# A change to a kernel

A Trainium2 kernel in raw Bass. Each change is traced through the code before it is run; then its result is given, and at the end why.

## The inputs

From the reference program:

~~~python
D_MODEL = 1024
BATCH = 1
SEQ = 256
DEPTH = 4
CHUNK = 64
N_MIXERS = 3
HEAD_DIM = 64
N_HEADS = D_MODEL // HEAD_DIM
D_FF = -(-8 * D_MODEL // (3 * 256)) * 256
RMS_EPS = 1e-6
ROPE_THETA = 10000.0
RW_DECAY_LORA = max(32, int(round(1.8 * D_MODEL ** 0.5 / 32)) * 32)
RW_AAA_LORA = max(32, int(round(1.8 * D_MODEL ** 0.5 / 32)) * 32)
RW_MV_LORA = max(32, int(round(1.3 * D_MODEL ** 0.5 / 32)) * 32)
RW_GATE_LORA = max(32, int(round(0.6 * D_MODEL ** 0.8 / 32)) * 32)
RW_GN_EPS = HEAD_DIM * 1e-5
SB_QBLOCK = 128
DS_TOPK_MAX = 256
DS_IDX_HEADS = 8
DS_IDX_DIM = 64
DS_QBLOCK = CHUNK
DS_IN_WIDTH = 3 * D_MODEL + DS_IDX_HEADS * DS_IDX_DIM + DS_IDX_DIM + DS_IDX_HEADS
N_RWKV = (DEPTH + 2) // 3
N_SB = (DEPTH + 1) // 3
N_DSA = DEPTH // 3
DEPTH_2 = 2
GRID_W = 64
CTX_LEN = 256
EPS = 1e-6
N_MOD = 9
D_FF_2 = 2816
CONV_A_W = 256
CONV_A_K = 3
SGU_W = 256
SGU_GROUPS = 4
SGU_GROUP_W = SGU_W // SGU_GROUPS
CHUNK_2 = 128
DA_HEADS = 4
DA_HEAD_DIM = 64
CONF_W = 256
def setup_inputs(seed=0):
    out = dict(first_inputs(seed))
    for name, value in second_inputs(seed + 1).items():
        if name != "x":
            out[name + "_2"] = value
    return out
def setup_inputs(seed=0):
    import zlib
    import numpy as np
    out = dict(_drawn_inputs(seed))
    spreads = {}
    factors = {'norm_mix': 3.098,
     'norm_ffn': 3.861,
     'rw_w1': 8.0,
     'rw_w2': 8.0,
     'rw_a0': 3.478,
     'rw_v0': 8.0,
     'rw_v1': 3.573,
     'rw_v2': 3.525,
     'rw_k_k': 5.325,
     'rw_k_a': 3.224,
     'rw_ln_w': 7.197,
     'rw_ln_b': 7.513,
     'ds_q_norm': 8.0,
     'ds_k_norm': 8.0,
     'norm_g_2': 4.588,
     'sgu_b_2': 56.1,
     'lam_p_2': 3.077,
     'subln_g_2': 200.0,
     'conf_db_2': 64.0,
     'conf_ln_g_2': 200.0,
     'conf_ln_b_2': 200.0,
     'final_g_2': 23.686}
    for name, (base, spread) in spreads.items():
        noise = np.random.default_rng([zlib.crc32(name.encode()), seed]).standard_normal(out[name].shape)
        drawn = base * np.exp(spread * noise) if base else spread * noise
        out[name] = jnp.asarray(drawn.astype(out[name].dtype))
    for name, factor in factors.items():
        out[name] = (out[name] * factor).astype(out[name].dtype)
    return out
~~~

## The kernel

This version passes the check below. Parts that the changes do not touch are left out, as marked.

~~~python
from contextlib import ExitStack, contextmanager
import numpy as np
import concourse.bass as bass
import concourse.mybir as mybir
F32 = mybir.dt.float32
F32R = mybir.dt.float32r
ACT = mybir.ActivationFunctionType
ALU = mybir.AluOpType
AX_X = mybir.AxisListType.X
P = 128
S = 256
TT = S // P
D = 1024
C = D // P
H = 16
DH = 64
# ... lines 17 to 19 left out
CHUNK = 64
NCH = S // CHUNK
# ... lines 22 to 30 left out
RING = 4
KPAN = 8
D2 = 2
N_MOD = 9
# ... lines 35 to 49 left out
class Counts:
# ... lines 51 to 57 left out
    def after(self, eng, sem, n=1):
        have = self.at(eng, sem) + n
        self.start(eng, sem, have)
        if (sem, name_of(eng)) in self.turns:
            i, per = self.turns[sem, name_of(eng)]
            assert have > 0
            return i * per + have
        return have if have > 0 else None
    @contextmanager
    def repeat(self, eng, n, per):
        with eng.Fori(0, n) as i:
            at = {sem: self.at(eng, sem) for sem in per}
            for sem, k in per.items():
                self.turns[sem, name_of(eng)] = (i, k)
            yield i
        for sem, k in per.items():
            assert self.at(eng, sem) == at[sem] + k
            self.start(eng, sem, at[sem] + n * k)
            del self.turns[sem, name_of(eng)]
class Projection:
    def __init__(self, name, steps, panels, tokens_out=False, direct=False):
        self.name, self.steps, self.panels = name, steps, panels
        self.tokens_out = tokens_out
        self.width = S if tokens_out else P
        self.direct = direct
        self.pps = len(panels)
        self.tiles = TT if tokens_out else 1 + max(p[4] for p in panels)
        self.body = RING // self.tiles
        self.n_panels = steps * self.pps
        self.n_tiles = 0 if direct else steps * self.tiles
# ... lines 88 to 93 left out
def constants():
# ... lines 95 to 100 left out
    half = DH // 2
# ... lines 102 to 136 left out
    at, cols, n = {}, [], 0
    for name, a in parts.items():
        a = np.asarray(a, np.float32)
        at[name] = (n, a.shape[1])
# ... lines 141 to 144 left out
    rows, at, n = [], {}, 0
# ... lines 146 to 148 left out
        at[name] = n
# ... lines 150 to 153 left out
    rows, at, n = [], {}, 0
    for name, k in (("conv_a_w_2", CA_K * D2), ("conf_dw_2", CF_K * D2), ("conf_db_2", D2),
                    ("conf_ln_g_2", D2), ("conf_ln_b_2", D2)):
        at[name] = n
        rows.append((name, n, k))
        n += k
    return rows, at, n
# ... lines 161 to 166 stand in the diff
            off = place[0] if at is None else at
            t = nc.alloc_sbuf_tensor_at(name, [P, cols], dt, offset=off)
            if at is None:
                place[0] += -(-cols * 4 // 64) * 64
            return t
        def sem(name):
            return ctx.enter_context(nc.semaphore(name))
# ... lines 174 to 191 stand in the diff
        eps = sb("eps", 2)
        STD = sb("STD", S)
# ... lines 194 to 199 stand in the diff
            w_at.append(place[0])
            W.append(sb(f"W{i}", C * S))
        HH = sb("HH", FC * S, F32R, at=w_at[0])
# ... lines 203 to 209 stand in the diff
        lwa2 = sb("lwa2", D)
        lg2 = sb("lg2", D)
        lgv2 = sb("lgv2", D)
        BRH, BRL = sb("BRH", 10 * S, F32R, at=l_at), sb("BRL", 10 * S, F32R, at=l_at + 10 * S * 4)
        assert place[0] <= nc.sbuf_usable_end, (place[0], nc.sbuf_usable_end)
        bank = [ctx.enter_context(nc.psum_tensor(f"bank{i}", [P, 512], F32)) for i in range(8)]
# ... lines 216 to 222 stand in the diff
            return VEC_v[:, :, VAT[name] + row:VAT[name] + row + 1].to_broadcast([P, C, S])
        counts = Counts()
        after, repeat = counts.after, counts.repeat
        const_landed = sem("const_landed")
        rows_landed = sem("rows_landed")
# ... lines 228 to 233 stand in the diff
        bank_free = sem("bank_free")
        operand_ready = sem("operand_ready")
        consts_set = sem("consts_set")
        vec_turned = sem("vec_turned")
        vec_ready = sem("vec_ready")
        x_turned = sem("x_turned")
# ... lines 240 to 245 stand in the diff
        silu_ready = sem("silu_ready")
        hidden_ready = sem("hidden_ready")
        dve_step = sem("dve_step")
# ... lines 249 to 262 left out
        direct_used = sem("direct_used")
# ... lines 264 to 298 left out
        hi_part = sem("hi_part")
# ... lines 300 to 327 left out
        AH_v, AL_v = v3(AH, AW), v3(AL)
# ... lines 329 to 334 left out
        order = []
        def plan(g):
            g.p0 = sum(x.n_panels for x in order)
            g.t0 = sum(x.n_tiles for x in order)
            order.append(g)
            G[g.name] = g
# ... lines 341 to 354 stand in the diff
                    plan(dense(f"sb.{n}", a["sb_w_qkv"][0], j * D, D, A, tokens_out=n == "v"))
                plan(dense("sb.out", a["sb_w_out"][0], 0, D, OUT))
            else:
                plan(dense("ds.q", a["ds_w_in"][0], 0, D, A))
                plan(dense("ds.qi", a["ds_w_in"][0], 3 * D, IDX_H * DH, A))
                plan(dense("ds.k", a["ds_w_in"][0], D, D, A))
                plan(dense("ds.v", a["ds_w_in"][0], 2 * D, D, A, tokens_out=True))
# ... lines 362 to 389 left out
        NORM_AFTER = {n: (X, True) for n in ("ffn0.down", "ffn1.down", "ffn2.down", "f21x.down")}
        NORM_AFTER |= {n: (CTX, True) for n in ("f10c.down", "f11c.down")}
        NORM_AFTER |= {n: (X, False) for n in ("f20c.down", "mix1c.v")}
        SPLIT_AFTER = {"rw0.out": "ffn0", "sb.out": "ffn1", "ds.out": "ffn2", "rw3.out": "ffn3", "ffn3.down": "f10x",
                       "f10x.down": "f10c", "mix0c.o": "f20c", "mix0x.o": "f20x", "f20x.down": "f11x",
                       "f11x.down": "f11c", "mix1x.o": "f21x"}
        def steps_of(eng, g, per, step, peel=False, last_straight=False):
            full = g.steps // g.body
            first = 1 if peel or any(counts.at(eng, x) < 0 for x in per) else 0
            last = full - (1 if last_straight else 0)
            for s in range(first * g.body):
                step(s, s % g.body)
            if last - first > 1:
# ... lines 403 to 405 left out
                begin = last * g.body
            else:
                begin = first * g.body
            for s in range(begin, g.steps):
                step(s, s % g.body)
        def load_panel(sp, g, s, slot, k=0):
# ... lines 412 to 430 stand in the diff
            behind_direct = at > 0 and order[at - 1].direct
            def step(s, j):
# ... lines 433 to 439 stand in the diff
                            sp.wait_ge(lo_ready, n)
                    load_panel(sp, g, s, slot, k)
            steps_of(sp, g, {lo_ready: g.body * g.pps}, step, peel=behind_direct)
        def pool_panels(pool, name):
            g = G[name]
            def step(s, j):
                for k, (_, _, _, nk, _, _) in enumerate(g.panels):
# ... lines 447 to 449 left out
                    pool.tensor_tensor(wlo[slot][:, 0:n], raw[slot][:, 0:n], whi[slot][:, 0:n],
                                                   ALU.subtract).then_inc(lo_ready, 1)
            steps_of(pool, g, {hi_ready: g.body * g.pps}, step)
        def act_round(act, g, q):
            slot, n = (g.p0 + q) % RING, g.panels[q % g.pps][3] * g.width
            act.wait_ge(raw_landed[slot], after(act, raw_landed[slot], 16))
            act.activation(whi[slot][:, 0:n], raw[slot][:, 0:n], ACT.Copy).then_inc(hi_ready, 1)
        def act_panels(act, name, work=None, by_hand=False, then=None):
            g = G[name]
            x_next, own = NORM_AFTER.get(name, (None, False))
            split_for = SPLIT_AFTER.get(name)
            at = order.index(g)
            following = order[at + 1] if at + 1 < len(order) else None
            def step(s, j):
                for k in range(g.pps):
                    act.wait_ge(panels_done, after(act, panels_done))
                    if work:
                        work(s, j, k)
                    q = j * g.pps + k + RING
                    if isinstance(s, int) and s * g.pps + k + RING >= g.n_panels:
                        if following and not following.direct:
                            act_round(act, following, s * g.pps + k + RING - g.n_panels)
                    else:
                        act_round(act, g, q)
# ... lines 474 to 483 stand in the diff
                    act_squares(act, x_next, s if own else min(C, squared[0] + 2))
            if by_hand:
                return lambda s: step(s, s % g.body)
            n = g.body * g.pps
            per = {panels_done: n, **{r: 16 * n // RING for r in raw_landed}}
            if work:
                per |= work.per
            if then:
                per |= then.per
# ... lines 493 to 509 stand in the diff
            if f.shift is None:
                return
            m = f.shift.unsqueeze(2)
# ... lines 513 to 534 stand in the diff
            if not split_for:
                dve_tiles(dve, name, take_residual(dve, x, gate))
                return
            tile = dve_tiles(dve, name, take_residual(dve, x, gate), by_hand=True)
            own = FFN[split_for].after_own
            for s in range(g.steps):
# ... lines 541 to 550 stand in the diff
        def act_squares(act, x, until):
            for c in range(squared[0], until):
                o = slice(c * S, (c + 1) * S)
                act.activation(W[8][:, o], x[:, o], ACT.Square).then_inc(squares_ready, 1)
            squared[0] = max(squared[0], until)
        def pe_panels(pe, name, fills=1, by_hand=False, chunked=False, chunk_ready=operand_ready, after_first=None):
            g = G[name]
            known = [0]
            if not chunked:
                pe.wait_ge(operand_ready, after(pe, operand_ready, fills))
# ... lines 561 to 564 left out
            def tokens_step(s, j):
                for k, (_, _, k0, nk, _, (oh, ol)) in enumerate(g.panels):
                    slot = (g.p0 + j * g.pps + k) % RING
                    pe.wait_ge(lo_ready, after(pe, lo_ready))
                    for tt in range(TT):
                        if k == 0:
                            free_bank()
                        ps = bank[(g.t0 + j * g.tiles + tt) % RING][:, 0:g.width]
# ... lines 573 to 578 left out
                    mm.then_inc(panels_done, 1)
            def step(s, j):
# ... lines 581 to 583 left out
                for k, (_, _, k0, nk, tile, (oh, ol)) in enumerate(g.panels):
                    slot = (g.p0 + j * g.pps + k) % RING
                    ps = bank[(g.t0 + j * g.tiles + tile) % RING]
                    if tile not in started:
                        free_bank()
                    pe.wait_ge(lo_ready, after(pe, lo_ready))
# ... lines 590 to 599 left out
                    mm.then_inc(panels_done, 1)
# ... lines 601 to 606 left out
        def dve_tiles(dve, name, take, per=None, by_hand=False):
            g = G[name]
            def step(s, j):
                dve.wait_ge(panels_done, after(dve, panels_done, g.pps))
# ... lines 611 to 615 left out
        def take_copy(dve, dst, scale=None):
            def take(s, j, banks):
# ... lines 618 to 620 left out
                else:
                    dve.tensor_scalar(o, banks[0][:, 0:S], scale, None, ALU.mult).then_inc(bank_free, 1)
            return take
        def take_tokens(dve, dst):
            def take(s, j, banks):
                for tt in range(TT):
                    dve.tensor_copy(dst[:, tt, bass.ds(s * S, S)], banks[tt][:, 0:S]).then_inc(bank_free, 1)
            return take
        def take_residual(dve, x, gate=None):
            def take(s, j, banks):
                o = x[:, bass.ds(s * S, S)]
                if gate is None:
                    dve.tensor_tensor(o, o, banks[0][:, 0:S], ALU.add).then_inc(bank_free, 1)
                else:
                    dve.scalar_tensor_tensor(o, banks[0][:, 0:S], gate[:, bass.ds(s, 1)], o,
                                                          ALU.mult, ALU.add).then_inc(bank_free, 1)
            return take
        def split(dve, src, dst=None):
            hi, lo = dst or A
            n = src.shape[1] // S
            src = src[:, :].rearrange("p (c t) -> p c t", t=S)
            dve.tensor_copy(hi[:, 0:n], src).then_inc(dve_step, 1)
            dve.wait_ge(dve_step, after(dve, dve_step))
            dve.tensor_tensor(lo[:, 0:n], src, hi[:, 0:n], ALU.subtract).then_inc(operand_ready, 1)
            dve.wait_ge(operand_ready, after(dve, operand_ready))
        def act_norm(act, x, h=None, shift=None):
# ... lines 647 to 649 left out
            act.activation(STD[:, :], bank[4][:, 0:S], ACT.Sqrt, bias=eps[:, 0:1], scale=1.0 / D).then_inc(std_ready, 1)
            if h is None:
                return
            for c in range(C):
                o, i = AH_v[:, c, 0:S], h[:, c * S:(c + 1) * S]
                act.wait_ge(h_ready, after(act, h_ready))
                if shift:
                    act.activation(o, i, ACT.Identity, bias=shift(c)).then_inc(hi_part, 1)
                else:
                    act.activation(o, i, ACT.Copy).then_inc(hi_part, 1)
# ... lines 660 to 664 left out
        def dve_norm(dve, x, gain, h, shift=None, to_operand=True):
# ... lines 666 to 668 left out
            def rest(c):
                o = slice(c * S, (c + 1) * S)
                dve.wait_ge(h_ready, after(dve, h_ready))
                dve.wait_ge(hi_part, after(dve, hi_part))
# ... lines 673 to 676 left out
                op.then_inc(operand_ready, 1)
# ... lines 678 to 684 left out
            if to_operand:
                rest(C - 2)
                rest(C - 1)
                dve.wait_ge(operand_ready, after(dve, operand_ready, C))
# ... lines 689 to 693 left out
        FFN = {}
# ... lines 695 to 699 left out
        def act_ffn(act, name):
# ... lines 701 to 703 left out
            def gate(s, j, k):
                if k == 0 and isinstance(s, int) and s == 0:
                    act.wait_ge(sums_ready, after(act, sums_ready))
                    act.activation(STD[:, :], bank[4][:, 0:S], ACT.Sqrt, bias=eps[:, 0:1], scale=1.0 / D).then_inc(std_ready, 1)
# ... lines 708 to 714 left out
                    op.then_inc(silu_ready, 1)
            gate.per = {gate_ready: 2}
# ... lines 717 to 724 stand in the diff
        def pe_ffn_down(pe, name, by_hand=False):
            return pe_panels(pe, f"{name}.down", chunked=True, chunk_ready=hidden_ready, by_hand=by_hand)
        def dve_ffn(dve, name):
            f = FFN[name]
            dve_low_parts(dve, name, C)
            low_made[0] = 0
            dve.wait_ge(operand_ready, after(dve, operand_ready, C))
# ... lines 732 to 736 left out
            def step(s, j):
                banks = [bank[(g.t0 + j * g.tiles + t) % RING] for t in range(g.tiles)]
                b = j % 2
                dve.wait_ge(panels_done, after(dve, panels_done))
# ... lines 741 to 743 left out
                dve.wait_ge(panels_done, after(dve, panels_done))
# ... lines 745 to 758 left out
                dve.tensor_tensor(HL[:, o], hidden, HH[:, o], ALU.subtract).then_inc(hidden_ready, 1)
# ... lines 760 to 763 left out
        def pe_heads(pe, mat, src, chunks=C, first=4):
# ... lines 765 to 776 left out
        def act_inverse_root(act, t):
            act.activation(t, t, ACT.Ln).then_inc(act_step, 1)
            act.wait_ge(act_step, after(act, act_step))
            act.activation(t, t, ACT.Exp, scale=-0.5).then_inc(root_ready, 1)
        RW_H, RW_D, RW_XA, RW_XB, RW_R, RW_K, RW_A, RW_CUM, RW_G = W[0], W[1], W[2], CTX, W[3], W[4], W[6], W[7], W[8]
        RW_Q, RW_P, RW_B, RW_C, RW_Y, RW_BONUS = W[3], W[0], W[1], W[4], W[6], W[2]
        lora_wa, lora_g, lora_gv = silu[0], silu[1], hid
        WEND = sb("WEND", C * NCH)
        Q4 = 512
        N_, GBQ, GCP, GCQ = (CTX[:, k * Q4:(k + 1) * Q4] for k in range(4))
        L_, VT, BT, CT = (W[7][:, k * Q4:(k + 1) * Q4] for k in range(4))
        work = [sb(f"scan{k}", Q4, at=a_at + k * Q4 * 4) for k in range(7)]
        IY, IX, IT, LOFF, RHS, SOL, STATE = (t[:, :] for t in work)
        KK_MIN = 1e-24
        HALF = [slice(h * Q4 // 2, (h + 1) * Q4 // 2) for h in range(2)]
        INV_BANKS = [(bank[0], bank[1], bank[2]), (bank[3], bank[4], bank[6])]
# ... lines 793 to 799 stand in the diff
        def rw_values(layer):
            return VF if layer == 0 else W[5]
        def lora_parts(layer):
            parts = [("w", RW_XB, lw1, L_W), ("a", RW_XB, la1, L_A)]
# ... lines 804 to 849 left out
        def act_lora(act, part, j):
# ... lines 851 to 862 left out
            dst = {"w": RW_CUM, "a": RW_A, "v": RW_XA, "g": RW_G}[name]
# ... lines 864 to 872 left out
        def act_rwkv(act, layer):
# ... lines 874 to 886 left out
            act.activation(RW_CUM[:, :], RW_XB[:, :], ACT.Exp, scale=-DECAY).then_inc(exp_ready, 1)
            act.activation(RW_XB[:, :], RW_XB[:, :], ACT.Exp, scale=DECAY).then_inc(exp_ready, 1)
            act_ada_rows(act, bank[0], ADA_FIRST)
            act_ada_place(act, layer // 3, bank[0], 0, ADA_FIRST)
            for ch in range(NCH):
                for k, t in enumerate((VT, BT, CT)):
                    act.wait_ge(turned_ready, after(act, turned_ready))
                    act.activation(t, bank[5 + k % 2][:, :], ACT.Copy).then_inc(turned_taken, 1)
                act.wait_ge(rhs_ready, after(act, rhs_ready))
                act.activation(RHS, bank[3][:, :], ACT.Copy).then_inc(rhs_taken, 1)
                for lv in range(1, 6):
                    for h, banks in zip(HALF, INV_BANKS):
                        act.wait_ge(inv_half, after(act, inv_half))
                        act.activation(IT[:, h], banks[0][:, h], ACT.Copy).then_inc(inv_half_taken, 1)
                act_ada_rows(act, ADA_BANK, 4)
                for h, banks in zip(HALF, INV_BANKS):
                    act.wait_ge(sol_ready, after(act, sol_ready))
                    act.activation(SOL[:, h], banks[0][:, h], ACT.Copy, scale=-1.0).then_inc(sol_taken, 1)
                act_ada_place(act, layer // 3, ADA_BANK, ADA_FIRST + 4 * ch, 4)
            out_panels = G[f"rw{layer}.out"]
            for slot in range(RING):
                counts.start(act, raw_landed[slot], 16 * out_panels.p0 // RING)
                act_round(act, out_panels, slot)
# ... lines 910 to 922 stand in the diff
            for k in range(ADA_N // P):
                mm = pe.transpose(ps[:, k * P:k * P + n], ada_tok[0:n, k * P:(k + 1) * P], const("ident")[0:n, 0:n])
            mm.then_inc(ada_turned, 1)
        def act_ada_rows(act, ps, groups):
            act.wait_ge(direct_used, after(act, direct_used, RING * groups))
            act.activation(ada_tok[0:32 * groups, :], ps[0:32 * groups, :], ACT.Copy).then_inc(ada_rows, 1)
        def act_ada_place(act, l, ps, first, groups):
            act.wait_ge(ada_turned, after(act, ada_turned))
            k = ADA_N // P
            o = both[l][:, first * k * 2:(first + groups) * k * 2].rearrange("p (g k s) -> p g k s", k=k, s=2)
            for g in range(groups):
                op = act.activation(o[:, g], ps[:, :].rearrange("p (k m) -> p k m", k=k)[:, :, 32 * g:32 * g + 2], ACT.Copy)
            op.then_inc(ada_ready, 1)
        def pe_ada_start(pe, layer):
# ... lines 937 to 945 stand in the diff
            halves = [[(c, slice(DH * hh, DH * hh + DH)) for c in range(C // 2 * h, C // 2 * (h + 1)) for hh in range(2)]
                      for h in range(2)]
            heads = halves[0] + halves[1]
            visits = [0]
# ... lines 950 to 960 stand in the diff
            for ch in range(NCH):
                def tok(t, c, r):
                    return t[r, c * S + ch * CHUNK:c * S + (ch + 1) * CHUNK]
                def sq(t, c, r):
                    return t[r, c * DH:(c + 1) * DH]
                for k, (l, r_) in enumerate(((RW_B, RW_P), (RW_P, RW_B), (RW_C, RW_P), (RW_B, RW_Q), (RW_C, RW_Q))):
# ... lines 967 to 1044 left out
        def dve_scan(dve, layer):
# ... lines 1046 to 1053 left out
            for ch in range(NCH):
                for k, (dst, mask) in enumerate(((N_, "before"), (L_, "below"), (GCP, "before"), (GBQ, "upto"), (GCQ, "upto"))):
                    dve.wait_ge(gram_ready, after(dve, gram_ready))
                    masked(dst, bank[k][:, :], mask).then_inc(gram_taken, 1)
# ... lines 1058 to 1067 left out
                for lv in range(1, 6):
                    for h, banks in zip(HALF, INV_BANKS):
                        dve.wait_ge(inv_off, after(dve, inv_off))
                        last = dve.tensor_tensor(IY[:, h], IY[:, h], banks[1][:, h], ALU.subtract)
                        if lv < 5:
                            dve.tensor_tensor(IX[:, h], IX[:, h], banks[2][:, h], ALU.subtract)
                            last = masked(LOFF[:, h], L_[:, h], f"lower{lv + 1}")
                        last.then_inc(inv_taken, 1)
                        dve.wait_ge(inv_taken, after(dve, inv_taken))
                for k, h in enumerate(HALF):
# ... lines 1078 to 1083 left out
                    src = STATE_BANKS[k][:, h]
                    if ch:
                        dve.tensor_tensor(STATE[:, h], STATE[:, h], src, ALU.add).then_inc(dve_step, 1)
                        dve.wait_ge(dve_step, after(dve, dve_step))
                        src = STATE[:, h]
                    dve.tensor_tensor(STATE[:, h].rearrange("p (c t) -> p c t", t=DH), src.rearrange("p (c t) -> p c t", t=DH),
                                      wend[:, cs, ch:ch + 1].to_broadcast([P, C // 2, DH]), ALU.mult).then_inc(state_ready, 1)
# ... lines 1091 to 1093 left out
        def dve_rwkv(dve, layer):
# ... lines 1095 to 1099 left out
            dve.tensor_tensor(d[:, :, 1:S], h[:, :, 0:S - 1], h[:, :, 1:S], ALU.subtract).then_inc(dve_step, 1)
# ... lines 1101 to 1133 left out
            if layer:
                dve.wait_ge(lora_mid, after(dve, lora_mid))
                dve.wait_ge(lora_taken, after(dve, lora_taken, 8))
                dve.tensor_tensor(RW_D[:, :], VF[:, :], V[:, :], ALU.subtract).then_inc(dve_step, 1)
# ... lines 1138 to 1142 left out
            dve.tensor_tensor(v3(kk), v3(RW_K), vec_b("rw_k_k", j), ALU.mult).then_inc(dve_step, 1)
# ... lines 1144 to 1147 left out
            dve.scalar_tensor_tensor(v3(t), v3(RW_A), -1.0, vec_b("rw_k_a", j), ALU.add, ALU.mult).then_inc(dve_step, 1)
            dve.wait_ge(dve_step, after(dve, dve_step))
            dve.scalar_tensor_tensor(RW_K[:, :], t[:, :], 1.0, RW_K[:, :], ALU.add, ALU.mult).then_inc(dve_step, 1)
            dve.wait_ge(dve_step, after(dve, dve_step))
            dve_heads(dve, lambda s, ps: dve.tensor_scalar(t[:, s], ps, KK_MIN, None, ALU.max)).then_inc(head_taken, 1)
# ... lines 1153 to 1161 left out
            dve.tensor_tensor(v3(b), v3(b), vec_b("rw_r_k", j), ALU.mult).then_inc(head_in, 1)
# ... lines 1163 to 1180 left out
            dve_heads(dve, lambda s, ps: dve.scalar_tensor_tensor(
                yc[:, s], ps, -1.0 / DH, y[:, s], ALU.mult, ALU.add)).then_inc(dve_step, 1)
# ... lines 1183 to 1208 left out
        SB_N = SB_AT[TT]
# ... lines 1210 to 1214 left out
        SB_BANK = (4, 5, 2, 3)
# ... lines 1216 to 1296 left out
        def dve_sb(dve, layer):
# ... lines 1298 to 1301 left out
            def masked(hd):
                b = hd % 4
                dve.wait_ge(exps_ready, after(dve, exps_ready))
                ps = bank[SB_BANK[b]][:, 0:SB_N]
# ... lines 1306 to 1362 left out
        def pe_ds(pe):
# ... lines 1364 to 1376 left out
            def index(hd):
                r, c = head_rows(hd)
                if hd >= 2:
                    pe.wait_ge(idx_act, after(pe, idx_act))
                for qt in range(TT):
                    mm = pe.matmul(bank[4 + hd % 2][:, qt * S:(qt + 1) * S],
                                   DS_QI[r, c * S + qt * P:c * S + (qt + 1) * P], DS_QI[r, 4 * S:5 * S],
                                   start=True, stop=True)
                mm.then_inc(idx_ready, 1)
# ... lines 1386 to 1441 left out
        def act_ds(act):
# ... lines 1443 to 1448 left out
            def index(n):
                act.wait_ge(idx_ready, after(act, idx_ready))
                if n >= 2:
                    act.wait_ge(idx_taken, after(act, idx_taken))
                act.activation(IDX[n % 2], bank[4 + n % 2][:, :], ACT.Relu).then_inc(idx_act, 1)
# ... lines 1454 to 1474 left out
            def turned(hd):
# ... lines 1476 to 1478 left out
                act.activation(DS_PT[hd % 2], bank[6 + hd % 2][:, :], ACT.Copy).then_inc(att_turned_taken, 1)
# ... lines 1480 to 1487 left out
        def dve_ds(dve, layer):
# ... lines 1489 to 1513 left out
            def mean_squares():
                dve_heads(dve, lambda s, ps: dve.tensor_scalar(DS_T[:, s], ps, 1.0 / DH, EPS, ALU.mult, ALU.add)).then_inc(head_taken, 1)
# ... lines 1516 to 1523 left out
            def index(hd):
                dve.wait_ge(idx_act, after(dve, idx_act))
                for qt in range(TT):
                    o = SC[:, qt * S:(qt + 1) * S]
                    op = dve.scalar_tensor_tensor(o, IDX[hd % 2][:, qt * S:(qt + 1) * S],
                                                  WI[:, qt * IDX_H + hd:qt * IDX_H + hd + 1], o, ALU.mult, ALU.add)
                op.then_inc(idx_taken, 1)
                dve.wait_ge(idx_taken, after(dve, idx_taken))
# ... lines 1532 to 1541 left out
            dve.wait_ge(bank_free, tiles_of("ds.k"))
# ... lines 1543 to 1578 left out
            def logits(hd):
# ... lines 1580 to 1584 left out
                dve.scalar_tensor_tensor(l, bank[4 + hd % 2][:, :], DH ** -0.5, SEL, ALU.mult, ALU.add).then_inc(dve_step, 1)
# ... lines 1586 to 1634 left out
        def sp_setup(sp):
# ... lines 1636 to 1638 left out
            for name, at, k in VEC_ROWS:
                sp.dma_start(ROWS[at:at + k, 0:D], table_view(name)).then_inc(rows_landed, 16)
# ... lines 1641 to 1649 left out
        def pe_turn_in(pe, src, quarters=((0, 0), (1, 1), (2, 2), (3, 3))):
# ... lines 1651 to 1656 left out
        def pe_setup(pe):
# ... lines 1658 to 1666 left out
            pe.transpose(bank[5][:, 2 * NV2:2 * NV2 + 12], ROWS3[0:12, :], const("ident")[0:12, 0:12]).then_inc(vec_turned, 1)
            pe.wait_ge(consts_set, after(pe, consts_set))
        def dve_turn_in(dve, dst, quarters=((0, 0), (1, 1), (2, 2), (3, 3))):
            for k, b in quarters:
                dve.wait_ge(x_turned, after(dve, x_turned))
                dve.tensor_copy(dst[:, k * 2 * S:(k + 1) * 2 * S], bank[b][:, :]).then_inc(x_ready, 1)
                dve.wait_ge(x_ready, after(dve, x_ready))
        def dve_setup(dve):
            dve.memset(eps[:, 0:1], EPS)
            dve.memset(cond[:, :], 0.0)
            dve.memset(ones[:, :], 1.0).then_inc(consts_set, 1)
# ... lines 1678 to 1684 stand in the diff
            dve.tensor_copy(VEC3[:, :], bank[5][:, 2 * NV2:2 * NV2 + 12]).then_inc(vec_ready, 1)
            dve.wait_ge(vec_ready, after(dve, vec_ready))
        def act_input(act):
            act.wait_ge(consts_set, after(act, consts_set))
            act.wait_ge(vec_ready, after(act, vec_ready, 2))
            act.wait_ge(x_ready, after(act, x_ready, 4))
        def pe_turn_out(pe, src):
            pe.wait_ge(turn_in, after(pe, turn_in))
            for k in range(4):
                tt, half = k // 2, k % 2
# ... lines 1695 to 1703 left out
        def sp_out(sp):
            for tt in range(TT):
                sp.wait_ge(out_ready, after(sp, out_ready, 2))
                sp.dma_start(out[0, tt * P:(tt + 1) * P, :], OUTROWS[:, tt * D:(tt + 1) * D]).then_inc(out_landed, 16)
# ... lines 1708 to 1730 left out
        def dve_lambda_out(dve, l):
            dve.wait_ge(lam_exp, after(dve, lam_exp))
            dve.tensor_tensor(LAM[:, 4:5], LAM[:, 1:2], LAM[:, 0:1], ALU.subtract).then_inc(dve_step, 1)
            dve.wait_ge(dve_step, after(dve, dve_step))
            dve.tensor_scalar(LAM[:, 5:6], LAM[:, 4:5], -lam_init[l], None, ALU.add).then_inc(dve_step, 1)
            dve.wait_ge(dve_step, after(dve, dve_step))
        def dve_modulation(dve, l):
            dve.wait_ge(ada_ready, (1 + NCH) * (l + 1))
            b4 = both[l][:, :].rearrange("p (n c s) -> p n c s", c=C, s=2)
            row = VAT["b_ada_2"] + l * N_MOD
            bias = VEC_v[:, :, row:row + N_MOD].rearrange("p c n -> p n c")
            for k, s in enumerate("xc"):
                m = MOD[l, s]
                dve.tensor_tensor(m.rearrange("p (n c) -> p n c", c=C), b4[:, :, :, k], bias, ALU.add).then_inc(dve_step, 1)
                dve.wait_ge(dve_step, after(dve, dve_step))
                for n in range(3):
                    g = VAT["norm_g_2"] + 3 * l + n
                    dve.scalar_tensor_tensor(
                        GAIN[l, s][:, n * C:(n + 1) * C], m[:, (3 * n + 1) * C:(3 * n + 2) * C], 1.0,
                        VEC_v[:, :, g], ALU.add, ALU.mult).then_inc(dve_step, 1)
# ... lines 1751 to 1759 left out
        def gain(l, s, n):
            return lambda c: GAIN[l, s][:, n * C + c:n * C + c + 1]
        def norm_ffn_gain(layer):
            return lambda c: vec("norm_ffn", layer, c)
        for layer in range(DEPTH):
# ... lines 1765 to 1832 left out
        def pe_total(pe, src, chunks=2):
# ... lines 1834 to 1837 left out
        def dve_layer_norm(dve, t):
# ... lines 1839 to 1847 left out
            def variance():
                dve.wait_ge(head_sums, after(dve, head_sums))
                dve.tensor_scalar(LN_STD, bank[4][:, 0:S], 1.0 / CF_W, EPS, ALU.mult, ALU.add).then_inc(head_taken, 1)
# ... lines 1851 to 1892 left out
        def act_diff(act, s):
# ... lines 1894 to 1902 left out
            def copied(u):
# ... lines 1904 to 1906 left out
                act.activation(DAT[u % 2][:, 0:nk], bank[6][:, 0:nk], ACT.Copy).then_inc(da_copied, 1)
# ... lines 1908 to 2372 left out
    table, at = constants()
# ... lines 2374 to 2381 left out
~~~

## The check

Each version is built for the chip and then run in the instruction-level simulator with its race detector on. The run must end, and the outputs must be finite and agree with the reference within bounds. A version can fail by a data race, a semaphore race, a deadlock, NaN or inf, wrong values, a read of memory that it has not written, or a refusal by the build. The simulator fills memory that was never written with NaN and refuses most reads of bytes that still belong to an earlier tile.

## Change 1, to the kernel above

~~~diff
--- before.py
+++ after.py
@@ -161,6 +161,11 @@
 def build(nc, a, out, CONST_AT):
     VEC_ROWS, VAT, NV = vector_rows()
     VEC2_ROWS, V2AT, NV2 = vector_rows_256()
+    ADA_N = 512
+    ADA_ROWS = D // RING
+    ADA_GROUPS = N_MOD * D // ADA_N
+    ADA_FIRST = ADA_GROUPS - 4 * NCH
+    ADA_SETS = 3
     with ExitStack() as ctx:
         place = [-(-nc.sbuf_base // 64) * 64]
         def sb(name, cols, dt=F32, at=None):
@@ -174,18 +179,19 @@
         def v3(t, n=S):
             return t[:, :].rearrange("p (c t) -> p c t", t=n)
         SLOT = KPAN * P
-        AW = S + 4
+        AW = S + 64
         raw = [sb(f"raw{i}", SLOT) for i in range(RING)]
         whi = [sb(f"whi{i}", SLOT, F32R) for i in range(RING)]
         wlo = [sb(f"wlo{i}", SLOT, F32R) for i in range(RING)]
+        ada_raw = [sb(f"ada_raw{i}", SLOT, at=place[0] - (2 * RING - i) * SLOT * 4) for i in range(2 * RING)]
         X = sb("X", C * S)
         CTX = sb("CTX", C * S)
         place[0] += 192
         a_at = place[0]
         AH, AL = sb("AH", C * AW, F32R), sb("AL", C * S, F32R)
+        VEC = sb("VEC", C * AW, at=a_at)
         place[0] += 64
         cst = sb("cst", sum(n for _, n in CONST_AT.values()))
-        VEC = sb("VEC", C * NV)
         VEC2 = sb("VEC2", 2 * NV2)
         VEC3 = sb("VEC3", 12)
         ones = sb("ones", P)
@@ -194,6 +200,7 @@
         RSTD = sb("RSTD", S)
         silu = [sb(f"silu{i}", S) for i in range(2)]
         hid = sb("hid", S)
+        place[0] += (64 - place[0]) % 256
         w_at = []
         W = []
         for i in range(9):
@@ -203,7 +210,7 @@
         HL = sb("HL", FC * S, F32R, at=w_at[0] + FC * S * 4)
         OUTH = sb("OUTH", C * S, F32R, at=w_at[7])
         OUTL = sb("OUTL", C * S, F32R, at=w_at[8])
-        SQSUM, SQ, SQLAST = (sb(f"sq{k}", S, at=w_at[5] + (C // 2 + k) * S * 4) for k in range(3))
+        SQSUM, SQLAST = (sb(f"sq{k}", S, at=w_at[5] + (C // 2 + k) * S * 4) for k in range(2))
         VF = sb("VF", C * S)
         l_at = place[0]
         lw1, la1, lg1, lv1 = sb("lw1", C * L_W), sb("la1", C * L_A), sb("lg1", C * L_G), sb("lv1", C * L_V)
@@ -216,7 +223,7 @@
         def const(name):
             o, n = CONST_AT[name]
             return cst[:, o:o + n]
-        VEC_v, VEC2_v = v3(VEC, NV), v3(VEC2, NV2)
+        VEC_v, VEC2_v = v3(VEC, AW)[:, :, AW - NV:AW], v3(VEC2, NV2)
         def vec(name, row, c):
             return VEC_v[:, c, VAT[name] + row:VAT[name] + row + 1]
         def vec_b(name, row):
@@ -228,6 +235,7 @@
         x_rows_landed = sem("x_rows_landed")
         lora_landed = sem("lora_landed")
         raw_landed = [sem(f"raw_landed{i}") for i in range(RING)]
+        ada_landed = [sem(f"ada_landed{i}") for i in range((ADA_SETS - 1) * RING)]
         hi_ready = sem("hi_ready")
         lo_ready = sem("lo_ready")
         panels_done = sem("panels_done")
@@ -240,6 +248,8 @@
         x_ready = sem("x_ready")
         squares_ready = sem("squares_ready")
         partial_squares = sem("partial_squares")
+        last_square = sem("last_square")
+        scaled_taken = sem("scaled_taken")
         gate_ready = sem("gate_ready")
         sums_ready = sem("sums_ready")
         std_ready = sem("std_ready")
@@ -341,14 +351,12 @@
         def plan_ffn(name, w_gate, gate_col, w_up, up_col, w_down, operand=A):
             plan(pair(f"{name}.up", w_gate, gate_col, C, w_up, up_col, C, F, operand, operand))
             plan(dense(f"{name}.down", w_down, 0, D, HID, kc=FC))
-        ADA_N = 512
-        ADA_ROWS = D // RING
-        ADA_PANELS = N_MOD * D // ADA_N * RING
         for layer in range(DEPTH):
             if layer % 3 == 0:
                 for j, n in enumerate("rkv"):
                     plan(dense(f"rw{layer}.{n}", a["rw_w_rkv"][layer // 3, j], 0, D, A))
-                plan(Projection(f"ada{layer // 3}", ADA_PANELS, [(a["w_ada_2"][layer // 3], 0, 0, C, 0, None)], direct=True))
+                plan(Projection(f"ada{layer // 3}", ADA_GROUPS * RING // ADA_SETS,
+                                [(a["w_ada_2"][layer // 3], 0, 0, C, 0, None)], direct=True))
                 plan(dense(f"rw{layer}.out", a["rw_w_out"][layer // 3], 0, D, OUT))
             elif layer % 3 == 1:
                 for j, n in enumerate("qkv"):
@@ -412,19 +420,32 @@
             w, col, k0, nk, _, _ = g.panels[k]
             src = w[k0 * P:(k0 + nk) * P, bass.ds(s * g.width + col, g.width)].rearrange("(c p) m -> p c m", p=P)
             sp.dma_start(raw[slot][:, 0:nk * g.width].rearrange("p (c m) -> p c m", m=g.width), src).then_inc(raw_landed[slot], 16)
+        def ada_slot(rnd, j):
+            k = rnd % ADA_SETS
+            return (raw[j], raw_landed[j]) if k == 0 else (ada_raw[(k - 1) * RING + j], ada_landed[(k - 1) * RING + j])
+        def ada_panel_of(rnd, j):
+            if rnd < ADA_FIRST:
+                return j % ADA_FIRST, rnd * (RING // ADA_FIRST) + j // ADA_FIRST
+            quad, quarter = divmod(rnd - ADA_FIRST, RING)
+            return ADA_FIRST + RING * quad + j, quarter
         def sp_direct(sp, name):
             g = G[name]
-            def load(group, j):
-                src = g.panels[0][0][j * ADA_ROWS:(j + 1) * ADA_ROWS, bass.ds(group * ADA_N, ADA_N)]
-                sp.dma_start(raw[j][:, :].rearrange("p (c m) -> p c m", m=ADA_N),
-                             src.rearrange("(c p) m -> p c m", p=P)).then_inc(raw_landed[j], 16)
-            for j in range(RING):
-                sp.wait_ge(lo_ready, after(sp, lo_ready))
-                load(0, j)
-            with repeat(sp, g.steps // RING - 1, {direct_used: RING}) as i:
+            w = g.panels[0][0]
+            used = int(name[3:]) * ADA_GROUPS * RING
+            before = sum(x.n_panels for x in order[:order.index(g)] if not x.direct)
+            for rnd in range(ADA_GROUPS):
+                if rnd == 1:
+                    sp.wait_ge(panels_done, before)
                 for j in range(RING):
-                    sp.wait_ge(direct_used, after(sp, direct_used))
-                    load(i + 1, j)
+                    if rnd == 0:
+                        sp.wait_ge(lo_ready, after(sp, lo_ready))
+                    elif rnd >= ADA_SETS:
+                        sp.wait_ge(direct_used, used + RING * (rnd - ADA_SETS) + j + 1)
+                    group, quarter = ada_panel_of(rnd, j)
+                    dst, landed = ada_slot(rnd, j)
+                    src = w[quarter * ADA_ROWS:(quarter + 1) * ADA_ROWS, group * ADA_N:(group + 1) * ADA_N]
+                    sp.dma_start(dst[:, :].rearrange("p (c m) -> p c m", m=ADA_N),
+                                 src.rearrange("(c p) m -> p c m", p=P)).then_inc(landed, 16)
         def sp_panels(sp, name):
             g = G[name]
             at = order.index(g)
@@ -433,7 +454,8 @@
                 for k in range(g.pps):
                     slot = (g.p0 + j * g.pps + k) % RING
                     if behind_direct and isinstance(s, int) and s * g.pps + k < RING:
-                        sp.wait_ge(direct_used, after(sp, direct_used))
+                        last = int(order[at - 1].name[3:]) * ADA_GROUPS * RING + RING * (ADA_GROUPS - ADA_SETS)
+                        sp.wait_ge(direct_used, last + s * g.pps + k + 1)
                     else:
                         n = after(sp, lo_ready)
                         if n is not None:
@@ -474,10 +496,9 @@
                     if then:
                         then(s, j, k)
                 if split_for:
-                    own_stream = FFN[split_for].after_own
-                    if own_stream and s > 0:
+                    if s > 0:
                         act.wait_ge(bank_free, g.t0 + s)
-                    act_high_parts(act, split_for, s if own_stream else s + 1)
+                    act_high_parts(act, split_for, chunks_until(FFN[split_for].after_own, s))
                 if x_next is not None and isinstance(s, int):
                     if own and s > squared[0]:
                         act.wait_ge(bank_free, g.t0 + s)
@@ -493,17 +514,34 @@
             steps_of(act, g, per, step, peel=then is not None, last_straight=True)
         squared = [0]
         high_made, low_made = [0], [0]
+        SCALED, SQUARE = bank[5][:, 0:S], bank[5][:, S:2 * S]
+        def chunks_until(own, s):
+            return s if own or s == 0 else s + 1
         def act_high_parts(act, name, until):
             f = FFN[name]
             for c in range(high_made[0], until):
-                act.activation(AH_v[:, c, 0:S], f.x[:, c * S:(c + 1) * S], ACT.Copy, scale=f.gain(c)).then_inc(hi_part, 1)
+                xc = f.x[:, c * S:(c + 1) * S]
+                if c == C - 1:
+                    act.wait_ge(partial_squares, after(act, partial_squares))
+                elif c:
+                    act.wait_ge(scaled_taken, after(act, scaled_taken))
+                act.activation(SCALED, xc, ACT.Copy, scale=f.gain(c))
+                if c < C - 1:
+                    act.activation(SQUARE, xc, ACT.Square)
+                act.activation(AH_v[:, c, 0:S], xc, ACT.Copy, scale=f.gain(c)).then_inc(hi_part, 1)
+                if c == C - 1:
+                    act.activation(SQLAST[:, :], xc, ACT.Square).then_inc(last_square, 1)
             high_made[0] = max(high_made[0], until)
         def dve_low_parts(dve, name, until):
-            f = FFN[name]
             for c in range(low_made[0], until):
                 dve.wait_ge(hi_part, after(dve, hi_part))
-                dve.scalar_tensor_tensor(AL_v[:, c, :], f.x[:, c * S:(c + 1) * S], f.gain(c), AH_v[:, c, 0:S],
-                                         ALU.mult, ALU.subtract).then_inc(operand_ready, 1)
+                dve.tensor_tensor(AL_v[:, c, :], SCALED, AH_v[:, c, 0:S], ALU.subtract).then_inc(operand_ready, 1)
+                if c == 0:
+                    dve.tensor_copy(SQSUM[:, :], SQUARE).then_inc(scaled_taken, 1)
+                elif c < C - 1:
+                    done = scaled_taken if c < C - 2 else partial_squares
+                    dve.wait_ge(scaled_taken, after(dve, scaled_taken))
+                    dve.tensor_tensor(SQSUM[:, :], SQUARE, SQSUM[:, :], ALU.add).then_inc(done, 1)
             low_made[0] = max(low_made[0], until)
         def dve_shift_columns(dve, name):
             f = FFN[name]
@@ -513,22 +551,6 @@
             dve.tensor_copy(AH_v[:, :, S:S + 1], m).then_inc(dve_step, 1)
             dve.wait_ge(dve_step, after(dve, dve_step))
             dve.tensor_tensor(AH_v[:, :, S + 1:S + 2], m, AH_v[:, :, S:S + 1], ALU.subtract)
-        def dve_partial_square(dve, name, c):
-            xc = FFN[name].x[:, c * S:(c + 1) * S]
-            dst = SQSUM if c == 0 else SQLAST if c == C - 1 else SQ
-            op = dve.tensor_tensor(dst[:, :], xc, xc, ALU.mult)
-            if c == C - 1:
-                op.then_inc(partial_squares, 1)
-                return
-            op.then_inc(dve_step, 1)
-            dve.wait_ge(dve_step, after(dve, dve_step))
-            if c:
-                op = dve.tensor_tensor(SQSUM[:, :], SQSUM[:, :], SQ[:, :], ALU.add)
-                if c == C - 2:
-                    op.then_inc(partial_squares, 1)
-                else:
-                    op.then_inc(dve_step, 1)
-                    dve.wait_ge(dve_step, after(dve, dve_step))
         def dve_residual(dve, name, x, gate=None, between=None):
             g = G[name]
             split_for = SPLIT_AFTER.get(name)
@@ -541,10 +563,7 @@
                 tile(s)
                 if s == 0:
                     dve_shift_columns(dve, split_for)
-                if own:
-                    dve.wait_ge(bank_free, g.t0 + s + 1)
-                dve_partial_square(dve, split_for, s)
-                dve_low_parts(dve, split_for, s if own else s + 1)
+                dve_low_parts(dve, split_for, chunks_until(own, s))
                 if between and s in between:
                     between[s]()
             dve.wait_ge(bank_free, tiles_of(name))
@@ -717,8 +736,8 @@
             act_panels(act, f"{name}.up", then=gate)
         def pe_ffn(pe, name):
             def norm_sums():
-                for k, t in enumerate((SQSUM, SQLAST)):
-                    pe.wait_ge(partial_squares, after(pe, partial_squares))
+                for k, (t, made) in enumerate(((SQSUM, partial_squares), (SQLAST, last_square))):
+                    pe.wait_ge(made, after(pe, made))
                     mm = pe.matmul(bank[4][:, 0:S], ones[:, :], t[:, :], start=k == 0, stop=k == 1)
                 mm.then_inc(sums_ready, 1)
             pe_panels(pe, f"{name}.up", chunked=True, after_first=norm_sums)
@@ -793,7 +812,7 @@
         OUT_BANKS, STATE_BANKS = (bank[5], bank[4]), (bank[2], bank[6])
         ADA_BANK = bank[7]
         VISITS = 1 + 5 * 4 + 4
-        ADA_FIRST = N_MOD * D // ADA_N - 4 * NCH
+        ADA_VISITS = (0, 3, 6, 9, 12, 15, 18, 20)
         cond = sb("cond", C * 32)
         ada_tok = sb("ada_tok", ADA_N, at=a_at + 7 * Q4 * 4)
         both = [sb(f"both{l}", N_MOD * C * 2) for l in range(D2)]
@@ -910,13 +929,18 @@
             act.wait_ge(head_taken, after(act, head_taken))
             act_inverse_root(act, RW_Y[:, :])
             act_panels(act, f"rw{layer}.out")
-        def pe_ada_panel(pe, group, j, ps, row):
-            pe.wait_ge(raw_landed[j], after(pe, raw_landed[j], 16))
-            for k in range(ADA_ROWS // P):
-                c = j * (ADA_ROWS // P) + k
-                mm = pe.matmul(ps[32 * row:32 * row + 32, :], cond[:, 32 * c:32 * c + 32], raw[j][:, k * ADA_N:(k + 1) * ADA_N],
+        def pe_ada_half(pe, rnd, half, ps):
+            for j in range(RING):
+                group, quarter = ada_panel_of(rnd, j)
+                row = group if group < ADA_FIRST else (group - ADA_FIRST) % RING
+                data, landed = ada_slot(rnd, j)
+                if half == 0:
+                    pe.wait_ge(landed, after(pe, landed, 16))
+                c = quarter * (ADA_ROWS // P) + half
+                mm = pe.matmul(ps[32 * row:32 * row + 32, :], cond[:, 32 * c:32 * c + 32], data[:, half * ADA_N:(half + 1) * ADA_N],
                                start=c == 0, stop=c == C - 1)
-            mm.then_inc(direct_used, 1)
+                if half == ADA_ROWS // P - 1:
+                    mm.then_inc(direct_used, 1)
         def pe_ada_turn(pe, ps, groups):
             n = 32 * groups
             pe.wait_ge(ada_rows, after(pe, ada_rows))
@@ -937,9 +961,9 @@
             for slot in range(RING):
                 counts.start(pe, raw_landed[slot], 16 * G[f"ada{layer // 3}"].p0 // RING)
             pe.wait_ge(bank_free, tiles_of(f"rw{layer}.v"))
-            for group in range(ADA_FIRST):
-                for j in range(RING):
-                    pe_ada_panel(pe, group, j, bank[0], group)
+            for rnd in range(ADA_FIRST):
+                for half in range(2):
+                    pe_ada_half(pe, rnd, half, bank[0])
             pe_ada_turn(pe, bank[0], ADA_FIRST)
         def pe_scan(pe, layer):
             V = rw_values(layer)
@@ -950,11 +974,12 @@
             def fill():
                 ch, v = visits[0] // VISITS, visits[0] % VISITS
                 visits[0] += 1
-                if v < 4 * RING:
+                if v in ADA_VISITS:
                     if ch and v == 0:
                         pe.wait_ge(ada_ready, after(pe, ada_ready))
-                    pe_ada_panel(pe, ADA_FIRST + 4 * ch + v // RING, v % RING, ADA_BANK, v // RING)
-                elif v == 4 * RING + 5:
+                    n = ADA_VISITS.index(v)
+                    pe_ada_half(pe, ADA_FIRST + RING * ch + n // 2, n % 2, ADA_BANK)
+                elif v == VISITS - 4:
                     pe_ada_turn(pe, ADA_BANK, 4)
             pe.wait_ge(scan_in, after(pe, scan_in))
             pe.wait_ge(ada_ready, after(pe, ada_ready))
@@ -1678,7 +1703,7 @@
             dve.wait_ge(consts_set, after(dve, consts_set))
             dve_turn_in(dve, X)
             dve.wait_ge(vec_turned, after(dve, vec_turned))
-            dve.tensor_copy(VEC[:, :], bank[4][:, 0:C * NV]).then_inc(vec_ready, 1)
+            dve.tensor_copy(VEC_v, bank[4][:, 0:C * NV].rearrange("p (c n) -> p c n", n=NV)).then_inc(vec_ready, 1)
             dve.wait_ge(vec_ready, after(dve, vec_ready))
             dve.wait_ge(vec_turned, after(dve, vec_turned))
             dve.tensor_copy(VEC2[:, :], bank[5][:, 0:2 * NV2])
~~~

### Trace

1. Hunks in order.
 - ADA constants move to the top, and `ADA_SETS = 3` is new.
 - `AW` goes from S+4 to S+64. `ada_raw` aliases `whi` and `wlo`. `VEC` loses its own space and becomes `[P, C*AW]` at `a_at`.
 - `W` gets an alignment step, and `SQ` is dropped.
 - `VEC_v` is now the last NV columns of each AW chunk.
 - New semaphores are `ada_landed`, `last_square` and `scaled_taken`.
 - The ada plan shrinks to 24 panels, and `sp_direct` and the waits in `sp_panels` are rewritten.
 - `act_high_parts` and `dve_low_parts` use bank 5 (SCALED, SQUARE), and `dve_partial_square` is removed.
 - `norm_sums` waits on two semaphores.
 - `pe_ada_half` and `ADA_VISITS` replace the panel visits.
 - The setup copy into `VEC_v` takes a rearranged source.

2. Ada numbers: 9·1024/512 gives ADA_GROUPS = 18 and ADA_FIRST = 2. `18*4//3` = 24 panels, a multiple of RING, so later slot numbers keep their phase. Set 0 (`raw`) takes rounds 0, 3, ..., 15, which is 6 loads per slot or 96 counts. That equals 16·24/4, as `counts.start(act, raw_landed[slot], 16 * out_panels.p0 // RING)` expects.

3. Does `ada_raw` overlap anything live? The eight slots begin 8·4096 bytes below `place`, exactly over `whi[0..3]` and `wlo[0..3]`. Round 1 writes `whi` after `sp.wait_ge(panels_done, before)`, when PE has ended every earlier panel. Round 3 slot 0 waits for `used + 1`, the use of round 0 slot 0. Round 17 slot 3 waits for used+60, the end of round 14. Each load is therefore behind the use of its own buffer.

4. Does the handoff to `rw.out` hold? The raw slot waits for `last + 1..4`, with last = used + 60, and these are round 15's uses. `whi` is rewritten by `act_round` after ACT's own `direct_used` waits, which sum to 8 + 4·16 = 72. Pool's `wlo` write follows `hi_ready`. This closes.

5. Accumulation order: round 0 gives groups 0,1,0,1 with quarters 0,0,1,1, and round 1 gives quarters 2 and 3. Per group the first matmul is c=0 (`start`) and the last is c=7. Rows are 32·row, so each group is in its own quadrant. The Trainium skill's PSUM page says `first_mm` clears bits per bank and written quadrant, so the groups do not disturb each other.

6. Visits: 25 per chunk. Halves fall at 0, 3, ..., 18, 20: eight halves, or four rounds, or 16 panels. The turn is at VISITS-4 = 21, the same visit as `4 * RING + 5`. ACT's `act_ada_rows` sits after the levels, whose fills reach visit 20. No cycle appears in the printed lines.

7. Square chain on bank 5, C = 8. At c=0 DVE copies SQUARE and raises `scaled_taken` to 1. For c=1..5 it waits 1..5 and raises it to 2..6. At c=6 it waits 6 and raises `partial_squares` by 1. ACT waits `scaled_taken` 1..6 for c=1..6, then `partial_squares` for c=7. PE takes `partial_squares` and `last_square` once each. The counts agree, and ACT never writes the bank before DVE's last read of it. Each DVE op here has one PSUM input (SCALED or SQUARE) beside an SBUF one, which is legal.

8. `chunks_until`: at s=0 it makes none. The own stream reaches 7 at s=7, and the other stream reaches 8. ACT's `bank_free` wait g.t0+s covers chunk s-1 for the own stream. The remainder is made in `dve_low_parts(dve, name, C)`. The removed DVE self-wait went with the square that needed it.

9. VEC inside AH: is the padding free? `AH_v` chunks are 320 columns. Writes are 0:256 plus `S:S+1` and `S+1:S+2`. With NV at most 62, VEC stays clear of those. The row table that fixes NV is left out.

10. Who else writes at `a_at`? `work = [sb(f"scan{k}", Q4, at=a_at + k * Q4 * 4) for k in range(7)]` is not in the diff. In bytes from `a_at`, AH with VEC spans 0..10240. IY is 0..2048, IX 2048..4096, IT 4096..6144, LOFF 6144..8192, RHS 8192..10240.
 VEC chunk c ends at 1280(c+1). Its last column for c=0 is at bytes 1276..1280, inside IY. Chunk 3's is at 5116..5120, inside IT. Chunk 7's is at 10236..10240, inside RHS.

11. Are those bytes really written? `act.activation(RHS, bank[3][:, :], ACT.Copy)` fills all 512 columns, so VEC chunks 6 and 7 are lost for any NV. `IT[:, h]` over both HALF slices fills IT and destroys chunk 3's entries. IY is updated across both halves too. This happens at ch=0 of layer 0.

12. Is VEC restored or finished with by then? Its only printed writer is `dve.tensor_copy(VEC_v, bank[4]...)` in `dve_setup`, before all layers. Later readers include `norm_ffn_gain` → `vec("norm_ffn", layer, c)`, used by `act_high_parts` after `rw0.out`; the `b_ada_2` bias and `norm_g_2` in `dve_modulation`; and `vec_b("rw_k_k", j)` in layer 3. All would read scan leftovers. In the earlier version VEC had its own space after `cst`, so the scan tiles did not reach it.

13. Which kind of failure? The bytes have been written, so no unwritten read arises. The scan's writes and the later readers are separated by the scan's and output projection's semaphore chains, so a race is not evident. The leftovers are finite fp32 values used as gains and biases. Overflow in the layer 3 scan is possible but not implied.

14. Forecast: the ada pipeline and the square chain close. The parameter table does not survive the first scan, on every schedule. FFN gains, the modulation and layer 3 parameters would be wrong and the outputs finite but far off. NaN or inf is the second choice.

Verdict before the run: it gives wrong values (chance of passing: 4 in 100).

### Result

The version read memory that it had not written, or went out of bounds.

~~~text
RuntimeError: Attempt to read data for sbuf tensor VEC_73 (id: 30) accessed memory that's potentially conflicting with
  - scan0_110 (line 173, 
~~~

## Trying a fix

Steps 10 to 12 found it: the message's `VEC_73` (id 30) is the table at `a_at`, `scan0_110` is `IY` there, allocated at line 173; the message then breaks off. The table must outlive the scan, so it needs private bytes; the padding and realignment then go.

~~~diff
--- before.py
+++ after.py
@@ -180,5 +180,5 @@
             return t[:, :].rearrange("p (c t) -> p c t", t=n)
         SLOT = KPAN * P
-        AW = S + 64
+        AW = S + 4
         raw = [sb(f"raw{i}", SLOT) for i in range(RING)]
         whi = [sb(f"whi{i}", SLOT, F32R) for i in range(RING)]
@@ -190,7 +190,7 @@
         a_at = place[0]
         AH, AL = sb("AH", C * AW, F32R), sb("AL", C * S, F32R)
-        VEC = sb("VEC", C * AW, at=a_at)
         place[0] += 64
         cst = sb("cst", sum(n for _, n in CONST_AT.values()))
+        VEC = sb("VEC", C * NV)
         VEC2 = sb("VEC2", 2 * NV2)
         VEC3 = sb("VEC3", 12)
@@ -201,5 +201,4 @@
         silu = [sb(f"silu{i}", S) for i in range(2)]
         hid = sb("hid", S)
-        place[0] += (64 - place[0]) % 256
         w_at = []
         W = []
@@ -224,5 +223,5 @@
             o, n = CONST_AT[name]
             return cst[:, o:o + n]
-        VEC_v, VEC2_v = v3(VEC, AW)[:, :, AW - NV:AW], v3(VEC2, NV2)
+        VEC_v, VEC2_v = v3(VEC, NV), v3(VEC2, NV2)
         def vec(name, row, c):
             return VEC_v[:, c, VAT[name] + row:VAT[name] + row + 1]
~~~

`VEC` again lies after `cst`, where neither the scan tiles nor `AH` reach it. Every non-aliased allocation returns to its size in the passing version, so the space assert should hold. The setup copy still fits, since `VEC_v` keeps its shape. The three-set ada loads and the bank 5 square chain stay; a race or an early overwrite of bank 5 there is the main remaining risk. Chance of passing: 83 in 100.

The patched version passed the check.

The pass, with the message, bears out that the overlap with the scan tiles stopped the run, though the patch also takes the table out of `AH`. The ada pipeline and bank 5 chain now pass within the whole. It was not run on a chip. The patch cures the fault but gives up the table's packing into `AH` and the `W` alignment, whose removal no run tested alone. "needs private bytes" is too strong: bytes that no other tile writes between the setup copy and the table's last read would suffice.

## Why change 1 failed

The deciding rule is the check's own: it refuses most reads of bytes that hold another tile's data. Before the change, `VEC` had its own space after `cst`, so reusing `a_at` for the scan was harmless. A chip would be harmed too: the code's addresses make the scan overwrite parameters that no printed line restores.

The trace in hindsight. The forecast was wrong in its letter, not in its cause. Steps 10 to 12 found the overlap and its lasting effect.

Step 13 went wrong: "The bytes have been written, so no unwritten read arises". It assumed that a written byte may be read under any name. The check also refuses most reads across tiles: `VEC` and the scan tiles are separate `sb(...)` tensors on the same bytes, so the read of `VEC` here is stopped before any output can be compared. Step 14 repeated the error by forecasting finite wrong values and ranking NaN second.

Step 7 has a small slip: it gives every DVE op an SBUF input beside the PSUM one, but the copy `dve.tensor_copy(SQSUM[:, :], SQUARE)` at c=0 has only the PSUM input. It is legal all the same.

The patched version passed with the ada loads and the square chain of steps 2 to 8 unchanged, which agrees with the trace's finding that both close.

To carry over. When a long-lived table is moved into the padding of another buffer, list every tensor placed at that base with its byte range, including those outside the diff. If one writes the table's bytes before a later read of those bytes under the table's name, and the table is not written again in between, this check stops at that read in most cases, before it compares values.
